# A change to a kernel

A Trainium2 kernel in raw Bass. Each change is traced through the code before it is run; then its result is given, and at the end why.

## The inputs

From the reference program:

~~~python
D_MODEL = 1024
BATCH = 1
SEQ = 512
DEPTH = 2
N_EVEN = (DEPTH + 1) // 2
N_ODD = DEPTH // 2
ALPHA = (2 * DEPTH) ** 0.25
BETA = (8 * DEPTH) ** -0.25
LN_EPS = 1e-5
SC_WIDTH = D_MODEL
SC_KERNEL = 3
SSM_INNER = D_MODEL
SSM_HEADDIM = 64
SSM_HEADS = SSM_INNER // SSM_HEADDIM
SSM_GROUPS = 2
SSM_STATE = 128
SSM_CONV = 4
SSM_CHUNK = 128
SSM_XBC = SSM_INNER + 2 * SSM_GROUPS * SSM_STATE
MIX0_IN = 3 * SC_WIDTH + SSM_INNER + SSM_XBC + SSM_HEADS
MIX0_OUT = SC_WIDTH + SSM_INNER
FOX_HEADS = 16
FOX_HEADDIM = D_MODEL // FOX_HEADS
FOX_WIDTH = FOX_HEADS * FOX_HEADDIM
FOX_IN = 3 * FOX_WIDTH + FOX_HEADS
FOX_BLOCK = 128
D_FF = 2816
FFN_KERNEL = 3
N_MIXERS = 2
N_ATTN_LAYERS = (DEPTH + N_MIXERS - 1) // N_MIXERS
N_GMLP_LAYERS = DEPTH // N_MIXERS
HEAD_DIM = 64
N_HEADS = D_MODEL // HEAD_DIM
N_KV_HEADS = N_HEADS // 4
KV_GROUP = N_HEADS // N_KV_HEADS
Q_WIDTH = N_HEADS * HEAD_DIM
KV_WIDTH = N_KV_HEADS * HEAD_DIM
QKV_WIDTH = Q_WIDTH + 2 * KV_WIDTH
GRID_W = 64
def setup_inputs(seed=0):
    out = dict(first_inputs(seed))
    for name, value in second_inputs(seed + 1).items():
        if name != "x":
            out[name + "_2"] = value
    return out
def setup_inputs(seed=0):
    import zlib
    import numpy as np
    out = dict(_drawn_inputs(seed))
    spreads = {}
    factors = {'ssm_conv_b': 8.0,
     'ssm_d': 3.624,
     'ssm_norm_g': 8.0,
     'ffn_conv_b': 8.0,
     'norm1_g_2': 3.237,
     'attn_q_norm_g_2': 8.0,
     'attn_k_norm_g_2': 8.0,
     'gmlp_b_in_2': 8.0,
     'gmlp_ln_g_2': 5.559,
     'gmlp_ln_b_2': 44.852,
     'gmlp_b_s_2': 5.918}
    for name, (base, spread) in spreads.items():
        noise = np.random.default_rng([zlib.crc32(name.encode()), seed]).standard_normal(out[name].shape)
        drawn = base * np.exp(spread * noise) if base else spread * noise
        out[name] = __import__('jax').numpy.asarray(drawn.astype(out[name].dtype))
    for name, factor in factors.items():
        out[name] = (out[name] * factor).astype(out[name].dtype)
    return out
~~~

## The kernel

This version passes the check below. Parts that the changes do not touch are left out, as marked.

~~~python
from contextlib import ExitStack
import numpy as np
import concourse.bass as bass
from concourse import mybir
F32 = mybir.dt.float32
F32R = mybir.dt.float32r
ALU = mybir.AluOpType
ACT = mybir.ActivationFunctionType
AX = mybir.AxisListType
P = 128
T = 512
NT = T // P
D = 1024
KD = D // P
HALF = 512
# ... lines 16 to 20 left out
HD = 64
# ... lines 22 to 45 left out
_n = 0
# ... lines 47 to 55 left out
_n = 0
for _name, _k in JIT:
    A0[_name] = _n
    _n += 2 * _k
# ... lines 60 to 65 stand in the diff
NRM_COUNT = {t: NRM_ORDER.index((t, 0)) + 1 for t in range(4)}
SMALL_AFTER, FORGET_AFTER, CUM_AFTER = 3, 8, 11
# ... lines 68 to 80 left out
def host_constants():
# ... lines 82 to 89 left out
    col = (t % 64 - 32).astype(np.float32)
# ... lines 91 to 103 left out
def build_in(ctx, nc, a, out):
# ... lines 105 to 122 left out
    xhi = take("xhi", [P, KD, T], F32R)
    xlo = take("xlo", [P, KD, T], F32R)
# ... lines 125 to 127 left out
    xres = take("xres", [P, NT, D])
# ... lines 129 to 134 left out
    def scratch(name, shape, kb, dt=F32):
        assert kb * KB + int(np.prod(shape[1:])) <= 32 * KB, name
        return at(name, shape, xt_at + 1024 * kb, dt)
# ... lines 138 to 149 left out
    modc = take("modc", [P, 2, 48])
    ccol = take("ccol", [P, KD])
    nscale = take("nscale", [P, 4, KD])
    stats = take("stats", [P, NT, 6, 6])
    mv = take("mv", [P, NT, 2])
    sumsq = take("sumsq", [P, NT, 2])
# ... lines 156 to 162 left out
    ps = ctx.enter_context(nc.psum_tensor("ps", [P, 8, 512], F32))
# ... lines 164 to 176 left out
    ssd_sq = arena("ssd_sq", [P, 2, HALF], 32)
    xdt = arena("xdt", [P, D], 40)
    xdd = arena("xdd", [P, D], 44)
    y_off = arena("y_off", [P, D], 76)
    prev = arena("prev", [P, D], 80)
    cbm = arena("cbm", [P, 2, P], 84)
    nrm = arena("nrm", [P, NT, D], 64)
    xf = arena("xf", [P, 2, T], 80)
    gb = actmem("gb", [P, 2, D], 0)
    gate = scratch("gate", [P, D], 0)
    junk = scratch("junk", [P, D], 4)
    gate_rows = nc.dram_tensor("gate_rows", (4, D), F32, kind="Internal").ap()
    hid_ff = arena("hid_ff", [P, NFF, T], 0)
    gt = arena("gt", [P, 2, T], 44)
    ut = arena("ut", [P, 2, T], 48)
    gs = arena("gs", [P, 2, T], 52)
    acc = arena("acc", [P, 48, P], 56)
    gb3 = arena("gb3", [P, 2, D], 44)
    ADA_N = 6 * D // 4
# ... lines 196 to 239 left out
    w_hi, w_lo = sem("w_hi"), sem("w_lo")
    unit_done = sem("unit_done")
# ... lines 242 to 249 left out
    res_add, gated = sem("res_add"), sem("gated")
    stat_done, aggr_done, sq_done, std_done, rstd_done = (
        sem("stat_done"), sem("aggr_done"), sem("sq_done"), sem("std_done"), sem("rstd_done"))
    nrm_done, xt_tp, xt_ev, xt_hi, xt_lo = (
        sem("nrm_done"), sem("xt_tp"), sem("xt_ev"), sem("xt_hi"), sem("xt_lo"))
# ... lines 255 to 265 left out
    ff_act, ff_dve = sem("ff_act"), sem("ff_dve")
    ada_in = [sem("ada_in0"), sem("ada_in1")]
    ada_acc, mod_tp, mod_sum, mod_done = sem("ada_acc"), sem("mod_tp"), sem("mod_sum"), sem("mod_done")
    fl_dve, fl_act, cum_mm, aug = sem("fl_dve"), sem("fl_act"), sem("cum_mm"), sem("aug")
    fqk_hi, fqk_lo, fv_ev, fv_ev_a, mask_ready = (
        sem(n) for n in ("fqk_hi", "fqk_lo", "fv_ev", "fv_ev_act", "mask_ready"))
# ... lines 272 to 279 left out
    relu_done, mlp_done = sem("relu_done"), sem("mlp_done")
# ... lines 281 to 289 left out
    blocks = [[("scw", a["sc_conv_w"][0].rearrange("k (c p) -> (k c) p", p=P), 24),
               ("ssmw", a["ssm_conv_w"][0].rearrange("k (c p) -> (k c) p", p=P), 48),
               ("ssmb", rows(a["ssm_conv_b"][0]), 12), ("normg", rows(a["ssm_norm_g"][0]), 8),
               ("n1g", a["norm1_g_2"].rearrange("l (c p) -> (l c) p", p=P), 16),
               ("n2g", a["norm2_g_2"].rearrange("l (c p) -> (l c) p", p=P), 16)]]
# ... lines 295 to 316 left out
    def col(name, i=0):
        if isinstance(i, int):
            return tab[:, TAB[name] + i:TAB[name] + i + 1]
        return tab[:, bass.ds(i + TAB[name], 1)]
# ... lines 321 to 498 left out
    def act_whi(act, start, e, j):
# ... lines 500 to 503 left out
        if not isinstance(u, int):
            act.wait_ge(unit_done, e + (start - RING + 1))
        elif u >= RING:
            act.wait_ge(unit_done, u - RING + 1)
        act.activation(whi[:, s], raw[:, s], ACT.Copy).then_inc(w_hi, 1)
    AHEAD = 3
    def bank_f(j):
        return 4 + j % 4
# ... lines 512 to 516 left out
    def act_table(act):
# ... lines 518 to 521 left out
        act.activation(tab[:, 4 * P:6 * P], ps[:, 1, 0:2 * P], ACT.Copy).then_inc(tab_ready, 1)
# ... lines 523 to 533 stand in the diff
        def tap(e, j):
            if not isinstance(e, int) or e:
                act_whi(act, S + AHEAD, e, j)
            act.wait_ge(unit_done, e + (S + 1))
# ... lines 538 to 563 left out
    def act_fv(act):
        S = U0["fv"]
# ... lines 566 to 570 left out
    def act_z(act):
        S = U0["z"]
# ... lines 573 to 589 left out
    def act_mix(act):
        S = U0["scp"]
# ... lines 592 to 603 left out
    def act_ssd_at(act, v):
# ... lines 605 to 631 left out
        if v in Y_AT:
            c = Y_AT.index(v)
            act.wait_ge(gt_u, c + 1)
            for g in range(2):
                act.activation(ssd_sq[:, g], xs_tok[:, c, g * HALF:(g + 1) * HALF], ACT.Square,
                               accum_out=sumsq[:, c, g:g + 1]).then_inc(gt_sq, 1)
# ... lines 638 to 650 left out
    def act_jit(act, name, src, after_h0=None, last=False, head=None):
        H, S, A = PAIRS[name], U0[name], A0[name]
# ... lines 653 to 656 left out
        def step(m0, k0, e, j, whi_too=True):
# ... lines 658 to 661 left out
        first = 2
        if head:
            head(act, split, step)
            first = 4
# ... lines 666 to 678 left out
    def act_next_whi(act, name, k):
        act_whi(act, END[name] + k, 0, 0)
    def act_sqrt_table(act, n):
        act.activation(warm[:, n:n + 1], eps_ln[:, 0:1], ACT.Sqrt)
    def load_gb(act, dst, g_ap, b_ap):
        act.dma_start(dst[:, 0], g_ap.to_broadcast([P, D])).then_inc(gb_in, 16)
        act.dma_start(dst[:, 1], b_ap.to_broadcast([P, D])).then_inc(gb_in, 16)
# ... lines 686 to 699 stand in the diff
            if lo == 10:
                act_first_splits(act, hid_ff)
            with act.Fori(lo, hi) as i:
                for b in range(2):
                    pr = i * 2 + b
                    act_whi(act, S + AHEAD, i * RING + 2 * b, 2 * b)
                    act.wait_ge(unit_done, i * RING + (S + 2 * b + 1))
                    act.activation(gt[:, b], ps[:, bank_f(2 * b)], ACT.Identity, scale=col(f"cw{L}_2g", pr),
                                   bias=col(f"cb{L}g", pr)).then_inc(ff_act, 1)
# ... lines 709 to 715 stand in the diff
                    act_whi(act, S + AHEAD, i * RING + 2 * b + 1, 2 * b + 1)
                    act.wait_ge(unit_done, i * RING + (S + 2 * b + 2))
                    if lo:
                        act.wait_ge(ff_dve, i * 10 + (FD + 5 * b - 5))
                    act.activation(ut[:, b], ps[:, bank_f(2 * b + 1)], ACT.Identity, scale=col(f"cw{L}_2u", pr),
                                   bias=col(f"cb{L}u", pr)).then_inc(ff_act, 1)
                    act.wait_ge(ff_dve, i * 10 + (FD + 5 * b + 2))
                    act.activation(gs[:, b], gt[:, b], ACT.Silu).then_inc(ff_act, 1)
    def act_fox_qk(act):
        S = U0["fqk"]
        for e in range(16):
            dst, scale = (qhi, HD ** -0.5) if e < 8 else (khi, 1.0)
            act_whi(act, S + AHEAD, e, e % RING)
            act.wait_ge(unit_done, S + e + 1)
            act.activation(dst[:, e % 8], ps[:, bank_f(e)], ACT.Copy, scale=scale).then_inc(fqk_hi, 1)
# ... lines 731 to 736 left out
    def act_attn(act, A, ptb, causal, hook=None, build=None):
# ... lines 738 to 747 left out
        for g in range(32 + LAG):
# ... lines 749 to 751 left out
            if g < 32:
                N = (QT[g % 4] + 1) * P if causal else T
                act.wait_ge(at_max, G + g + 1)
                for n in (2 * g, 2 * g + 1):
                    if n >= PSLOTS:
                        act.wait_ge(at_tp, B + n - PSLOTS + 1)
                    act.activation(pbuf[:, n % PSLOTS, 0:N], ps[:, n % 4, 0:N], ACT.Exp, bias=rowst[:, 0, n:n + 1],
                                   accum_out=rowst[:, 1, n:n + 1]).then_inc(at_exp, 1)
            if build:
                build(g)
    def act_square(act, s, h, tiles_ready):
        for t in range(NT):
            tiles_ready(t)
            if t:
                act.wait_ge(sq_done, 8 * s - 4 + 4 * h + t)
            act.activation(junk[:, h * HALF:(h + 1) * HALF], xres[:, t, h * HALF:(h + 1) * HALF], ACT.Square,
                           accum_out=sumsq[:, t, h:h + 1]).then_inc(sq_done, 1)
    def act_rms_std(act, s, t, scale, bias):
        act.activation(std2[:, t:t + 1], sumsq[:, t, 1:2], ACT.Sqrt, scale=scale, bias=bias).then_inc(rms_std, 1)
    def act_rms_tail(act, s, r, name, early):
        act_next_whi(act, name, 1)
# ... lines 773 to 780 stand in the diff
            act.wait_ge(sq_done, 8 * s + t + 1)
            act_rms_std(act, s, t, 1.0 / D, mv[:, t, 1:2])
    def act_double_tail(act, r, name):
        def square(t):
            act.wait_ge(res_done, 4 * r + t + 1)
            if t:
                act.wait_ge(sq_done, t)
            act.activation(junk[:], xres[:, t], ACT.Square, accum_out=sumsq[:, t, 1:2]).then_inc(sq_done, 1)
            act.wait_ge(sq_done, t + 1)
            act_rms_std(act, 0, t, 1.0 / D, eps_ln[:, 1:2])
        def norm(t, h):
            c = slice(h * HALF, (h + 1) * HALF)
            act.wait_ge(rms_rstd, t + 1)
            act.activation(nrm[:, t, c], xres[:, t, c], ACT.Copy, scale=rstd2[:, t:t + 1]).then_inc(nrm_done, 1)
# ... lines 795 to 810 left out
    def act_qkv(act):
        S = U0["qkv"]
# ... lines 813 to 815 left out
        for e in range(13):
            if e < 12:
                act_whi(act, S + AHEAD, e, e % 4)
            if e in (4, 8):
# ... lines 820 to 830 left out
                act.activation(hsum[:, 1, :, 0:nh], hsum[:, 0, :, 0:nh], ACT.Sqrt, scale=1.0 / HD,
                               bias=eps_ln[:, 1:2]).then_inc(q_std, 1)
# ... lines 833 to 849 left out
    def act_mlp(act, L):
        S = U0[f"mu{L}"]
        def unit(e, j):
            act_whi(act, S + AHEAD, e, j)
            act.wait_ge(unit_done, e + (S + 1))
            v = e + (32 * L - 1)
            if not isinstance(v, int) or v > 0:
                act.wait_ge(mlp_done, v)
            act.activation(relu[:, j % 2], ps[:, bank_f(j)], ACT.Relu).then_inc(relu_done, 1)
# ... lines 859 to 866 left out
    def act_gv(act):
        S = U0["gv"]
# ... lines 869 to 899 left out
    def act_gu(act):
        S = U0["gu"]
# ... lines 902 to 918 left out
    def gate_head(s):
        def head(act, split, step):
# ... lines 921 to 928 left out
            if s == 1 or s == 3:
                act.wait_ge(mlp_done, 32 if s == 1 else 64)
            act.wait_ge(unit_done, U0[("o", "md0", "go", "md1")[s]])
# ... lines 932 to 934 left out
    def _(act):
# ... lines 936 to 940 left out
        act.activation(ccol[:], tab[:, TAB["c"]:TAB["c"] + KD], ACT.Silu).then_inc(prep, 1)
# ... lines 942 to 954 stand in the diff
        act_fv(act)
        def beside_fox(g):
            if g == EARLY:
                act.wait_ge(unit_done, END["fv"])
                for t in range(2):
                    act.activation(vtok[:, t, HALF:], ps[:, 4 + t], ACT.Copy).then_inc(fv_ev_a, 1)
# ... lines 961 to 963 left out
        def fo_head(act, split, step):
            act.wait_ge(at_o, 6)
            step(2, 2, 0, 0)
            act.wait_ge(at_o, 8)
# ... lines 968 to 980 stand in the diff
        def beside(g):
# ... lines 982 to 987 left out
        for s, (name, src) in enumerate((("o", oT2), ("md0", hid_mlp), ("go", vg), ("md1", hid_mlp))):
# ... lines 989 to 996 left out
            def squares(h, r=r, s=s):
                act_square(act, s + 1, h, lambda t: act.wait_ge(res_add, 8 * r + 4 * h + t + 1))
            if name == "md1":
                act_jit(act, name, src, last=True, head=gate_head(s))
            else:
                act_jit(act, name, src, after_h0=lambda: squares(0), head=gate_head(s))
# ... lines 1003 to 1009 stand in the diff
        for k in range(KD):
            dve.wait_ge(xt_tp, k + 1)
# ... lines 1012 to 1022 stand in the diff
    def dve_xbc(dve):
        with dve.Fori(0, 3) as i:
            for j in range(4):
                c, src = cv0[:, j % 2], ps[:, bank_f(j)]
# ... lines 1027 to 1033 left out
    def dve_soft(dve, s_dve, s_act, base_mm, bias, positive, dst, beside=None):
# ... lines 1035 to 1076 left out
    def dve_mix(dve):
        S = U0["scp"]
# ... lines 1079 to 1174 left out
    def dve_jit(dve, name, src, after_h0, head=None, head_at=2, done=0):
# ... lines 1176 to 1181 left out
        first = done
        if head:
# ... lines 1184 to 1186 left out
            first = head_at
# ... lines 1188 to 1197 left out
    def dve_ln_tile(dve, r, h, t):
        x = xres[:, t, h * HALF:(h + 1) * HALF]
        n = 8 * r + 4 * h + t + 1
        dve.scalar_tensor_tensor(x, x, ALPHA, ps[:, 4 * h + t], ALU.mult, ALU.add).then_inc(res_add, 1)
        dve.wait_ge(res_add, n)
        dve.bn_stats(stats[:, t, h], x).then_inc(stat_done, 1)
    def dve_ln_half0(dve, r, name):
        dve.wait_ge(unit_done, U0[name] + PAIRS[name])
# ... lines 1206 to 1209 left out
    def dve_ln_moments(dve, r, name, t):
        wait_tile(dve, r, name, t)
        dve_ln_tile(dve, r, 1, t)
        dve.wait_ge(stat_done, 8 * r + 4 + t + 1)
        dve.bn_aggr(mv[:, t], stats[:, t, 0:2].rearrange("p a b -> p (a b)")).then_inc(aggr_done, 1)
    def dve_ln_inverse(dve, r, t):
        dve.wait_ge(std_done, NT * r + t + 1)
        dve.reciprocal(rstd[:, t:t + 1], std[:, t:t + 1]).then_inc(rstd_done, 1)
        dve.wait_ge(rstd_done, NT * r + t + 1)
    def dve_ln_tail(dve, r, name):
        def norm(t, h):
# ... lines 1221 to 1237 stand in the diff
            dve.scalar_tensor_tensor(xres[:, t], xres[:, t], mv[:, t, 0:1], gb3[:, 0], ALU.subtract, ALU.mult
                                     ).then_inc(res_mul, 1)
            dve.wait_ge(res_mul, NT * r + t + 1)
            dve.scalar_tensor_tensor(xres[:, t], xres[:, t], rstd[:, t:t + 1], gb3[:, 1], ALU.mult, ALU.add
                                     ).then_inc(res_done, 1)
        def inverse(t):
            dve.wait_ge(rms_std, t + 1)
            dve.reciprocal(rstd2[:, t:t + 1], std2[:, t:t + 1]).then_inc(rms_rstd, 1)
# ... lines 1246 to 1255 left out
    def dve_resid(dve, r, k):
        def scale(t):
            dve.tensor_tensor(xres[:, t], nrm[:, t], gb[:, 0], ALU.mult).then_inc(res_mul, 1)
        def shift(t):
            dve.wait_ge(res_mul, 4 * r + t + 1)
            dve.tensor_tensor(xres[:, t], xres[:, t], gb[:, 1], ALU.add).then_inc(res_done, 1)
        if k == 3:
            dve.wait_ge(gb_in, 32 * (r + 1))
            dve.wait_ge(nrm_done, 8 * r + 8)
            scale(0)
            scale(1)
        if k == 4:
            shift(0)
        if k == 5:
            scale(2)
        if k == 6:
            shift(1)
        if k == KD - 1:
            scale(3)
            shift(2)
            shift(3)
# ... lines 1277 to 1317 left out
        hi, lo, scale = (qhi, qlo, HD ** -0.5) if e < 8 else (khi, klo, 1.0)
# ... lines 1319 to 1375 left out
    def dve_gated_tile(dve, s, h, t):
        r, c, part = 4 + s, slice(h * HALF, (h + 1) * HALF), ps[:, 4 * h + t]
        dve.tensor_tensor(part, part, gate[:, c], ALU.mult).then_inc(gated, 1)
        dve.wait_ge(gated, 8 * s + 4 * h + t + 1)
        dve.tensor_tensor(xres[:, t, c], part, xres[:, t, c], ALU.add).then_inc(res_add, 1)
    def dve_gated_half0(dve, s, name):
        dve.wait_ge(unit_done, U0[name] + PAIRS[name])
# ... lines 1383 to 1385 left out
    def dve_rms_tail(dve, s, name):
        def inverse(t):
            dve.wait_ge(rms_std, 4 * (s + 1) + t + 1)
            dve.reciprocal(rstd[:, t:t + 1], std2[:, t:t + 1]).then_inc(rms_rstd, 1)
            dve.wait_ge(rms_rstd, 4 * (s + 1) + t + 1)
        def norm(t, h):
            c = slice(h * HALF, (h + 1) * HALF)
# ... lines 1393 to 1410 stand in the diff
            dve_gated_tile(dve, s, 1, t)
# ... lines 1412 to 1418 stand in the diff
                              ).then_inc(q_tab, 1)
# ... lines 1420 to 1470 left out
    def dve_mlp(dve, L):
        def unit(e, j):
            dve.wait_ge(relu_done, e + (32 * L + 1))
            dve.scalar_tensor_tensor(hid_mlp[:, bass.ds(e, 1)], ps[:, bank_f(j):bank_f(j) + 1], 0.0,
                                     relu[:, j % 2:j % 2 + 1], ALU.max, ALU.mult).then_inc(mlp_done, 1)
# ... lines 1476 to 1479 left out
    def dve_gm(dve):
        S = U0["gv"]
# ... lines 1482 to 1529 left out
    def _(dve):
# ... lines 1531 to 1535 left out
        dve.tensor_tensor(wf_lo_t[:], wf_raw[:], wf_hi_t[:].bitcast(F32), ALU.subtract).then_inc(wf_lo, 1)
# ... lines 1537 to 1543 left out
        dve.memset(mv[:], 0.0).then_inc(sc_step, 1)
# ... lines 1545 to 1556 stand in the diff
        for e in range(FORGET_AFTER):
# ... lines 1558 to 1566 left out
        def beside_fox(g):
            if g == EARLY:
                dve_fv(dve, 1, (2, 3))
            if g == 29:
                dve_first_splits(dve, "fo", oT1)
# ... lines 1572 to 1578 stand in the diff
        dve.wait_ge(mod_done, 2)
        for s in range(4):
            m0 = 24 * (s % 2) + 8
            g0 = TAB["n1g" if s % 2 == 0 else "n2g"] + 8 * (s // 2)
            dve.scalar_tensor_tensor(nscale[:, s], modc[:, s // 2, m0:m0 + KD], 1.0, tab[:, g0:g0 + KD], ALU.add, ALU.mult
# ... lines 1584 to 1595 left out
        for s, (name, src) in enumerate((("o", oT2), ("md0", hid_mlp), ("go", vg), ("md1", hid_mlp))):
# ... lines 1597 to 1600 left out
            if name == "md1":
                dve_mlp(dve, 1)
            dve_jit(dve, name, src, lambda: dve_gated_half0(dve, s, name), done=2)
            if name == "md1":
# ... lines 1605 to 1611 stand in the diff
        return pe.matmul(out, ll, rh, start=False, stop=stop)
    def pe_xt_block(pe, src, k, t):
        return pe.transpose(ps[:, k % 4, t * P:(t + 1) * P], src[:, t, k * P:(k + 1) * P], ident)
# ... lines 1615 to 1617 left out
    def pe_xt_first(pe):
# ... lines 1619 to 1621 left out
        for k in range(4):
            for t in range(NT):
                ins = pe_xt_block(pe, xres, k, t)
            ins.then_inc(xt_tp, 1)
        pe_busy(pe, KEEP_START[1])
    def pe_xt_tile(pe, q, t):
        if t == 0:
            pe.wait_ge(res_add, 8 * q - 4)
        pe.wait_ge(nrm_done, 8 * (q - 1) + NRM_COUNT[t])
        for k in range(4):
# ... lines 1632 to 1640 stand in the diff
    def pe_x_late(pe, k):
        pe.wait_ge(xb_in, 32)
        pe.wait_ge(xt_lo, k - 3)
        for t in range(NT):
            ins = pe_xt_block(pe, xres, k, t)
        ins.then_inc(xt_tp, 1)
    def pe_table(pe):
        pe.wait_ge(tab_in, TAB_LOADS)
        pe.wait_ge(xt_lo, 6)
        for b in range(NTAB):
# ... lines 1651 to 1657 stand in the diff
            return (w[:, slot].rearrange("p (k n) -> p k n", k=KD) for w in (whi, wlo))
        def unit(e, j):
            pe.wait_ge(w_lo, e + (S + 1))
            wh, wl = parts(j)
# ... lines 1662 to 1669 stand in the diff
                    if h == 0:
                        pe.wait_ge(w_lo, e + 1)
                    elif e == 2:
                        pe_table(pe)
                    wh, wl = parts(e)
                    for k in range(4 * h, 4 * h + 4):
                        if e == 0:
                            pe.wait_ge(xt_lo, k + 1)
                        ins = mm3(pe, ps[:, bank_f(e)], wh[:, k], wl[:, k], xhi[:, k], xlo[:, k], k == 0, k == KD - 1)
                    if h:
                        ins.then_inc(unit_done, 1)
                    elif e == 0:
# ... lines 1682 to 1698 stand in the diff
                after(e)
        if after:
            for e in range(RING, n):
                s, v = freed(e // RING, e % RING)
                pe.wait_ge(s, v)
                unit(e, e % RING)
                after(e)
        elif n // RING == 2:
            for e in range(RING, n):
                s, v = freed(1, e % RING)
                pe.wait_ge(s, v)
                unit(e, e % RING)
        else:
            with pe.Fori(1, n // RING) as i:
                for j in range(RING):
# ... lines 1714 to 1735 stand in the diff
            if h == 0:
                pe.wait_ge(aug, AUG)
            else:
                pe.wait_ge(fqk_lo, 16)
# ... lines 1740 to 1746 left out
    def pe_t_tail(pe, u0, a_pair, bank0, q):
        for t, i in ((0, 0), (1, 0), (0, 1), (1, 1), (2, 0), (2, 1), (3, 0), (3, 1)):
            u, s = u0 + i, (a_pair + i) % 2
            pe.wait_ge(w_lo, u + 1)
            pe.wait_ge(a_lo, a_pair + i + 1)
            wh = whi[:, u % RING].rearrange("p (k n) -> p k n", k=2)
            wl = wlo[:, u % RING].rearrange("p (k n) -> p k n", k=2)
            out, c = ps[:, bank0 + t], slice(t * P, (t + 1) * P)
            for k in range(2):
                pe.matmul(out, ahi[:, s, k, c], wh[:, k], start=False, stop=False, skip_group_check=True)
                pe.matmul(out, ahi[:, s, k, c], wl[:, k], start=False, stop=False, skip_group_check=True)
                ins = pe.matmul(out, alo[:, s, k, c], wh[:, k], start=False, stop=False, skip_group_check=True)
            if t == NT - 1:
# ... lines 1760 to 1769 stand in the diff
                pe_busy(pe, KEEP_BUSY[t])
    def pe_t_jit(pe, name, free, mid=None, head=None, q=None):
        H, S, A = PAIRS[name], U0[name], A0[name]
        for h in range(2):
            for s, v in free(h):
                pe.wait_ge(s, v)
            def unit(m0, e, j, first):
                pe.wait_ge(a_lo, e + (A + m0 + 1))
                s = (m0 + j) % 2
                pe_t_unit(pe, S + m0, e, j, 4 * h, ahi[:, s], alo[:, s], first)
            unit(h * H, 0, 0, True)
            if h:
                run(pe, H - 3, lambda e, j: unit(H + 1, e, j, False))
                pe_t_tail(pe, S + 2 * H - 2, A + 2 * H - 2, 4, q)
            elif head:
                unit(1, 0, 0, False)
                if mid:
                    mid(pe)
                unit(2, 0, 0, False)
                head(pe)
                run(pe, H - 3, lambda e, j: unit(3, e, j, False))
            else:
                run(pe, H - 1, lambda e, j: unit(1, e, j, False))
# ... lines 1793 to 1802 left out
    def pe_z(pe):
        S = U0["z"]
# ... lines 1805 to 1813 left out
    def pe_mix(pe):
        S = U0["scp"]
        pe.wait_ge(z_done, 4)
        for v in range(MIX):
# ... lines 1818 to 1822 left out
            wh, wl = (w[:, (S + v) % RING].rearrange("p (k n) -> p k n", k=KD) for w in (whi, wlo))
# ... lines 1824 to 1986 left out
    def pe_qkv(pe):
        S = U0["qkv"]
# ... lines 1989 to 2002 stand in the diff
        units(2, range(3))
# ... lines 2004 to 2026 left out
    def pe_mod(pe, L):
        pe.wait_ge(ada_acc, 32 * (L + 1))
        pe.wait_ge(ff_dve, 110 * (L + 1))
        for b in range(12):
            if b >= 4:
                pe.wait_ge(mod_sum, 12 * L + b - 3)
            for i in range(4):
                ins = pe.transpose(ps[:, 4 + b % 4, i * P:(i + 1) * P], acc[:, 4 * b + i], ident)
# ... lines 2035 to 2042 stand in the diff
            if cc >= 4:
                pe.wait_ge(gm_z, cc - 3)
            for t in range(NT):
                for r0, r1, g in gm_pieces(cc):
# ... lines 2047 to 2060 stand in the diff
                    if g % 4 == 3:
                        ins.then_inc(ws_tp, 1)
# ... lines 2063 to 2075 left out
        for e in range(NGM):
# ... lines 2077 to 2080 left out
            pe.wait_ge(w_lo, SU + e + 1)
            wh, wl = (w[:, (SU + e) % RING].rearrange("p (k n) -> p k n", k=KD) for w in (whi, wlo))
            for k in range(KD):
                ins = mm3(pe, ps[:, bank_f(e)], wh[:, k], wl[:, k], xhi[:, k], xlo[:, k], k == 0, k == KD - 1)
            ins.then_inc(unit_done, 1)
# ... lines 2086 to 2088 left out
    def _(pe):
        pe_xt_first(pe)
        pe_f(pe, "xbc", lambda i, j: (xbc_conv, i * 12 + (3 * j - 9)), q=0)
        pe.wait_ge(tab_ready, 2)
        pe_small(pe, 0)
        pe_z(pe)
# ... lines 2095 to 2122 stand in the diff
    nc = bacc.Bacc("TRN2", target_bir_lowering=False, num_devices=1)
    consts, cs, onehot = host_constants()
# ... lines 2125 to 2133 left out
~~~

## The check

Each version is built for the chip and then run in the instruction-level simulator with its race detector on. The run must end, and the outputs must be finite and agree with the reference within bounds. A version can fail by a data race, a semaphore race, a deadlock, NaN or inf, wrong values, a read of memory that it has not written, or a refusal by the build. The simulator fills memory that was never written with NaN and refuses most reads of bytes that still belong to an earlier tile. The race detector takes semaphore waits and drains, with what follows from them, as order. Queue order serves between TensorE's matmuls and transposes, except in the row-tile case below; on another engine it does not order a compute instruction's write after an earlier compute instruction's read, whatever the distance. It also counts as data races, when nothing orders them, two engines on one PSUM bank and 32-partition quadrant, reads included; two matmuls from different row tiles of one tiling mode into one bank and quadrant; and two Pool instructions in which different Q7 cores both read or both write the same 16 partitions, the cores being counted from each operand's start partition. A wait on an engine's compute instruction covers its earlier compute instructions. Most reads of SBUF or PSUM bytes last written under another tensor's name are refused, padding included.

## Change 1, to the kernel above

~~~diff
--- before.py
+++ after.py
@@ -60,6 +60,12 @@
 K_BUILDS, Q_FIRST, Q1_STEPS = 4, 2, 20
 EARLY = 2
 GU_SLOTS = 4
+PARTED = (1, 2, 3, 5, 6, 7)
+XT0 = [0]
+for _q in range(8):
+    XT0.append(XT0[-1] + (12 if _q in PARTED else 8))
+EV0 = [_n - 8 for _n in XT0]
+PART = (slice(0, 256), slice(256, 512))
 NRM_ORDER = ((0, 0), (1, 0), (0, 1), (2, 0), (3, 0), (1, 1), (2, 1), (3, 1))
 KEEP_BUSY = (0, 18, 0, 16)
 KEEP_START = (14, 24)
@@ -523,11 +529,23 @@
         act.wait_ge(small_in, 16 * 5)
         act.activation(wf_hi_t[:], wf_raw[:], ACT.Copy).then_inc(wf_hi, 1)
         act.wait_ge(tab_ready, 2)
-    def act_xt(act, q, scale, bias):
-        for k in range(KD):
-            act.wait_ge(xt_tp, KD * q + k + 1)
+    def norm_scale(s):
+        return lambda k: nscale[:, s, k:k + 1]
+    def norm_shift(s):
+        return lambda k: modc[:, s // 2, 24 * (s % 2) + k:24 * (s % 2) + k + 1]
+    def act_xt_part(act, q, scale, bias, h):
+        c = PART[h]
+        for k in range(4):
+            act.wait_ge(xt_tp, XT0[q] + 4 * h + k + 1)
             if k >= 2:
-                act.wait_ge(xt_lo, KD * q + k - 1)
+                act.wait_ge(xt_lo, XT0[q] + 4 * h + k - 1)
+            act.activation(xf[:, k % 2, c], ps[:, k, c], ACT.Identity, scale=scale(k), bias=bias(k)).then_inc(xt_ev, 1)
+    def act_xt(act, q, scale, bias, k0=0):
+        n = XT0[q] + (4 if k0 else 0)
+        for k in range(k0, KD):
+            act.wait_ge(xt_tp, n + k + 1)
+            if k >= 2:
+                act.wait_ge(xt_lo, n + k - 1)
             act.activation(xf[:, k % 2], ps[:, k % 4], ACT.Identity, scale=scale(k), bias=bias(k)).then_inc(xt_ev, 1)
     def act_xbc(act):
         S = U0["xbc"]
@@ -686,14 +704,18 @@
     def act_ln_std(act, r, t):
         act.wait_ge(aggr_done, NT * r + t + 1)
         act.activation(std[:, t:t + 1], mv[:, t, 1:2], ACT.Sqrt, bias=eps_ln[:, 0:1]).then_inc(std_done, 1)
-    def act_ln_tail(act, r, name, g_ap, b_ap):
+    def act_ln_tail(act, r, name, g_ap, b_ap, scale, bias):
         act_next_whi(act, name, 1)
         act_sqrt_table(act, r)
-        for t in range(NT):
-            act_ln_std(act, r, t)
-            if t == 1:
-                act_next_whi(act, name, 2)
+        act_ln_std(act, r, 0)
+        act_ln_std(act, r, 1)
+        act_xt_part(act, r + 1, scale, bias, 0)
+        act_ln_std(act, r, 2)
+        act_next_whi(act, name, 2)
+        act_ln_std(act, r, 3)
         load_gb(act, gb, g_ap, b_ap)
+        act_xt_part(act, r + 1, scale, bias, 1)
+        act_xt(act, r + 1, scale, bias, 4)
     def act_ffn(act, L):
         S, FA, FD = U0[f"up{L}"], 66 * L, 110 * L
         for lo, hi, ada in FFN_PARTS:
@@ -709,7 +731,7 @@
                     if ada:
                         for s in range(2):
                             if lo == 0:
-                                act.wait_ge(xt_lo, KD * (2 * L + 2))
+                                act.wait_ge(xt_lo, XT0[2 * L + 2])
                             if lo or b:
                                 act.wait_ge(ada_acc, i * 4 + (32 * L + 2 * b + s - 1))
                             act.dma_start(adaraw[s][:], w_ada[L][:, bass.ds(i, 1), 2 * b + s]).then_inc(ada_in[s], 16)
@@ -773,8 +795,10 @@
         act_sqrt_table(act, 3 + s)
         act.wait_ge(half_sq, s)
         for t in range(NT):
-            if t == 2 and early:
-                act_next_whi(act, name, 2)
+            if t == 2:
+                if early:
+                    act_next_whi(act, name, 2)
+                act_xt_part(act, r + 1, norm_scale(s), norm_shift(s), 0)
             act.wait_ge(res_add, 8 * r + 4 + t + 1)
             act.wait_ge(sq_done, 8 * s + t)
             act.activation(junk[:, HALF:], xres[:, t, HALF:], ACT.Square, accum_out=sumsq[:, t, 1:2]).then_inc(sq_done, 1)
@@ -942,13 +966,13 @@
         act_z(act)
         act_mix(act)
         act_jit(act, "out0", ya_yb, head=act_out0_head)
-        act_ln_tail(act, 0, "out0", a["ln_mix_g"][0:1], a["ln_mix_b"][0:1])
-        act_xt(act, 1, lambda k: col("lnm0g", k), lambda k: col("lnm0b", k))
+        act_ln_tail(act, 0, "out0", a["ln_mix_g"][0:1], a["ln_mix_b"][0:1],
+                    lambda k: col("lnm0g", k), lambda k: col("lnm0b", k))
         act_ffn(act, 0)
         act_jit(act, "dn0", hid_ff, head=ffn_head(0))
-        act_ln_tail(act, 1, "dn0", a["ln_ffn_g"][0:1], a["ln_ffn_b"][0:1])
+        act_ln_tail(act, 1, "dn0", a["ln_ffn_g"][0:1], a["ln_ffn_b"][0:1],
+                    lambda k: col("lnf0g", k), lambda k: col("lnf0b", k))
         act.dma_start(wf_raw[:], w_fox[:, :, 3 * D:3 * D + 16]).then_inc(small_in, 16)
-        act_xt(act, 2, lambda k: col("lnf0g", k), lambda k: col("lnf0b", k))
         act.wait_ge(small_in, 16 * 6)
         act.activation(wf_hi_t[:], wf_raw[:], ACT.Copy).then_inc(wf_hi, 1)
         act_fox_qk(act)
@@ -968,13 +992,11 @@
             step(3, 3, 0, 0)
         act_attn(act, 0, ptb1, True, hook=beside_fox)
         act_jit(act, "fo", oT1, head=fo_head)
-        act_ln_tail(act, 2, "fo", a["ln_mix_g"][1:2], a["ln_mix_b"][1:2])
-        act_xt(act, 3, lambda k: col("lnm1g", k), lambda k: col("lnm1b", k))
+        act_ln_tail(act, 2, "fo", a["ln_mix_g"][1:2], a["ln_mix_b"][1:2],
+                    lambda k: col("lnm1g", k), lambda k: col("lnm1b", k))
         act_ffn(act, 1)
         act_jit(act, "dn1", hid_ff, head=ffn_head(1))
         act_double_tail(act, 3, "dn1")
-        norm_scale = lambda s: (lambda k: nscale[:, s, k:k + 1])
-        norm_shift = lambda s: (lambda k: modc[:, s // 2, 24 * (s % 2) + k:24 * (s % 2) + k + 1])
         act_xt(act, 4, norm_scale(0), norm_shift(0))
         act_next_whi(act, "dn1", 2)
         act_qkv(act)
@@ -1003,7 +1025,8 @@
                 act_rms_tail(act, s + 1, r, name, early=name != "md0")
                 if name == "md0":
                     act.dma_start(wsraw[:], a["gmlp_w_s_2"][0].rearrange("g p q -> p g q")).then_inc(ws_in, 16)
-                act_xt(act, 5 + s, norm_scale(s + 1), norm_shift(s + 1))
+                act_xt_part(act, 5 + s, norm_scale(s + 1), norm_shift(s + 1), 1)
+                act_xt(act, 5 + s, norm_scale(s + 1), norm_shift(s + 1), 4)
                 if name == "md0":
                     act_next_whi(act, name, 2)
     def dve_x_first(dve):
@@ -1012,11 +1035,21 @@
             dve.tensor_copy(xhi[:, k], ps[:, k % 4]).then_inc(xt_hi, 1)
             dve.wait_ge(xt_hi, k + 1)
             dve.tensor_tensor(xlo[:, k], ps[:, k % 4], xhi[:, k].bitcast(F32), ALU.subtract).then_inc(xt_lo, 1)
-    def dve_xt(dve, q, resid=None):
-        for k in range(KD):
-            dve.wait_ge(xt_ev, KD * (q - 1) + k + 1)
+    def dve_xt_part(dve, q, h):
+        c = PART[h]
+        for k in range(4):
+            dve.wait_ge(xt_ev, EV0[q] + 4 * h + k + 1)
+            dve.tensor_copy(xhi[:, k, c], xf[:, k % 2, c]).then_inc(xt_hi, 1)
+            dve.wait_ge(xt_hi, XT0[q] + 4 * h + k + 1)
+            dve.tensor_tensor(xlo[:, k, c], xf[:, k % 2, c], xhi[:, k, c].bitcast(F32), ALU.subtract).then_inc(xt_lo, 1)
+    def dve_xt(dve, q, resid=None, k0=0):
+        n = 4 if k0 else 0
+        if resid is not None:
+            dve_resid(dve, resid, 3)
+        for k in range(k0, KD):
+            dve.wait_ge(xt_ev, EV0[q] + n + k + 1)
             dve.tensor_copy(xhi[:, k], xf[:, k % 2]).then_inc(xt_hi, 1)
-            dve.wait_ge(xt_hi, KD * q + k + 1)
+            dve.wait_ge(xt_hi, XT0[q] + n + k + 1)
             dve.tensor_tensor(xlo[:, k], xf[:, k % 2], xhi[:, k].bitcast(F32), ALU.subtract).then_inc(xt_lo, 1)
             if resid is not None:
                 dve_resid(dve, resid, k)
@@ -1221,17 +1254,19 @@
             c = slice(h * HALF, (h + 1) * HALF)
             dve.tensor_scalar(nrm[:, t, c], xres[:, t, c], mv[:, t, 0:1], rstd[:, t:t + 1], ALU.subtract, ALU.mult
                               ).then_inc(nrm_done, 1)
+        for h in range(2):
+            dve_ln_moments(dve, r, name, h and 3)
+            if not h:
+                dve_ln_moments(dve, r, name, 1)
+            for t in (2 * h, 2 * h + 1):
+                dve_ln_inverse(dve, r, t)
+                norm(t, 0)
+            if not h:
+                dve_ln_moments(dve, r, name, 2)
+            dve_xt_part(dve, r + 1, h)
         for t in range(NT):
-            dve_ln_moments(dve, r, name, t)
-            if t:
-                dve_ln_inverse(dve, r, t - 1)
-                norm(t - 1, 0)
-            if t == 2:
-                norm(0, 1)
-        dve_ln_inverse(dve, r, 3)
-        norm(3, 0)
-        for t in range(1, NT):
             norm(t, 1)
+        dve_xt(dve, r + 1, resid=r, k0=4)
     def dve_double_tail(dve, r, name):
         def affine(t):
             dve_ln_inverse(dve, r, t)
@@ -1393,18 +1428,24 @@
             dve.tensor_scalar(nrm[:, t, c], xres[:, t, c], rstd[:, t:t + 1], None, ALU.mult).then_inc(nrm_done, 1)
         dve.wait_ge(sq_done, 8 * (s + 1))
         dve.tensor_scalar(mv[:, :, 1], sumsq[:, :, 0], 1.0 / D, EPS, ALU.mult, ALU.add).then_inc(half_sq, 1)
-        for t in range(NT):
+        def tile(t):
             wait_tile(dve, 4 + s, name, t)
             dve_gated_tile(dve, s, 1, t)
-            if t:
-                inverse(t - 1)
-                norm(t - 1, 0)
-            if t == 2:
-                norm(0, 1)
-        inverse(3)
-        norm(3, 0)
-        for t in range(1, NT):
+        tile(0)
+        tile(1)
+        for t in range(2):
+            inverse(t)
+            norm(t, 0)
+        tile(2)
+        dve_xt_part(dve, 5 + s, 0)
+        tile(3)
+        for t in range(2, 4):
+            inverse(t)
+            norm(t, 0)
+        dve_xt_part(dve, 5 + s, 1)
+        for t in range(NT):
             norm(t, 1)
+        dve_xt(dve, 5 + s, k0=4)
     def dve_last_tail(dve, s, name):
         for t in range(NT):
             wait_tile(dve, 4 + s, name, t)
@@ -1412,7 +1453,7 @@
     def dve_qkv(dve):
         n = 0
         dve.wait_ge(qkg_in, 48)
-        dve.wait_ge(xt_lo, 40)
+        dve.wait_ge(xt_lo, XT0[5])
         for z in range(2):
             g2 = qkg[:, z].rearrange("p (d e) -> p d e", e=2)
             dve.tensor_tensor(gcs[:, z, :, 0], cs[:, :, 0], qkg[:, z].unsqueeze(1).to_broadcast([P, NT, HD]), ALU.mult
@@ -1545,12 +1586,10 @@
         dve_mix(dve)
         dve_jit(dve, "out0", ya_yb, lambda: dve_ln_half0(dve, 0, "out0"), head=dve_gate_norm, done=2)
         dve_ln_tail(dve, 0, "out0")
-        dve_xt(dve, 1, resid=0)
         dve_ffn(dve, 0)
         dve.wait_ge(ff_dve, 110)
         dve_jit(dve, "dn0", hid_ff, lambda: dve_ln_half0(dve, 1, "dn0"), head=lambda dve: dve_mod(dve, 0), head_at=4, done=2)
         dve_ln_tail(dve, 1, "dn0")
-        dve_xt(dve, 2, resid=1)
         dve.wait_ge(wf_hi, 2)
         dve.tensor_tensor(wf_lo_t[:], wf_raw[:], wf_hi_t[:].bitcast(F32), ALU.subtract).then_inc(wf_lo, 1)
         dve_fox_hot(dve)
@@ -1572,7 +1611,6 @@
         dve_attn(dve, 0, oT1, ptb1, True, hook=beside_fox)
         dve_jit(dve, "fo", oT1, lambda: dve_ln_half0(dve, 2, "fo"), done=2)
         dve_ln_tail(dve, 2, "fo")
-        dve_xt(dve, 3, resid=2)
         dve_ffn(dve, 1)
         dve.wait_ge(ff_dve, 220)
         dve_jit(dve, "dn1", hid_ff, lambda: dve_ln_half0(dve, 3, "dn1"), head=lambda dve: dve_mod(dve, 1), head_at=4, done=2)
@@ -1605,7 +1643,6 @@
                 dve_last_tail(dve, s, name)
             else:
                 dve_rms_tail(dve, s, name)
-                dve_xt(dve, 5 + s)
     def mm3(pe, out, lh, ll, rh, rl, start, stop):
         pe.matmul(out, lh, rh, start=start, stop=False)
         pe.matmul(out, lh, rl, start=False, stop=False)
@@ -1632,9 +1669,19 @@
             ins = pe_xt_block(pe, nrm, k, t)
             if t == NT - 1:
                 ins.then_inc(xt_tp, 1)
+    def pe_xt_part(pe, q, h):
+        if h == 0:
+            pe.wait_ge(res_add, 8 * q - 4)
+        pe.wait_ge(nrm_done, 8 * (q - 1) + 2 * h + 2)
+        for k in range(4):
+            if h:
+                pe.wait_ge(xt_ev, EV0[q] + k + 1)
+            for t in (2 * h, 2 * h + 1):
+                ins = pe_xt_block(pe, nrm, k, t)
+            ins.then_inc(xt_tp, 1)
     def pe_xt_late(pe, q, k):
         pe.wait_ge(nrm_done, 8 * q)
-        pe.wait_ge(xt_ev, KD * (q - 1) + k - 3)
+        pe.wait_ge(xt_ev, EV0[q] + (4 if q in PARTED else 0) + k - 3)
         for t in range(NT):
             ins = pe_xt_block(pe, nrm, k, t)
         ins.then_inc(xt_tp, 1)
@@ -1651,7 +1698,7 @@
             ins = pe.transpose(ps[:, b // 4, (b % 4) * P:(b % 4 + 1) * P], tabraw[:, b], ident)
             if b in (3, 5):
                 ins.then_inc(tab_tp, 1)
-    def pe_f(pe, name, freed, q=None, first=(), after=None):
+    def pe_f(pe, name, freed, q=None, after=None):
         S, n = U0[name], NUNITS[name]
         def parts(j):
             slot = (S + j) % RING
@@ -1662,8 +1709,6 @@
             for k in range(KD):
                 ins = mm3(pe, ps[:, bank_f(j)], wh[:, k], wl[:, k], xhi[:, k], xlo[:, k], k == 0, k == KD - 1)
             ins.then_inc(unit_done, 1)
-        for s, v in first:
-            pe.wait_ge(s, v)
         if q == 0:
             for h in range(2):
                 for e in range(3):
@@ -1682,17 +1727,37 @@
                         for k in range(4, KD):
                             pe_x_late(pe, k)
         elif q is not None:
-            for k in range(KD):
-                pe.wait_ge(xt_lo, KD * q + k + 1)
+            def product(e, k, c, stop=False):
+                wh, wl = parts(e)
+                out, rh, rl = ps[:, bank_f(e), c], xhi[:, k, c], xlo[:, k, c]
+                pe.matmul(out, wh[:, k], rh, start=k == 0 and c is PART[0], stop=False, skip_group_check=True)
+                pe.matmul(out, wh[:, k], rl, start=False, stop=False, skip_group_check=True)
+                return pe.matmul(out, wl[:, k], rh, start=False, stop=stop, skip_group_check=True)
+            for h in range(2):
+                for k in range(4):
+                    pe.wait_ge(xt_lo, XT0[q] + 4 * h + k + 1)
+                    for e in range(2):
+                        if not h and k == 0:
+                            pe.wait_ge(w_lo, S + e + 1)
+                            pe.wait_ge(res_add, 8 * q - 3 + e)
+                        product(e, k, PART[h])
+                if h:
+                    for k in range(4, KD):
+                        pe_xt_late(pe, q, k)
+                for k in range(4):
+                    if not h and k == 0:
+                        pe.wait_ge(w_lo, S + 3)
+                        pe.wait_ge(res_add, 8 * q - 1)
+                    if not h and k == 3:
+                        pe_xt_part(pe, q, 1)
+                    product(2, k, PART[h])
+            for k in range(4, KD):
+                pe.wait_ge(xt_lo, XT0[q] + 4 + k + 1)
                 for e in range(3):
-                    if k == 0:
-                        pe.wait_ge(w_lo, S + e + 1)
-                    wh, wl = parts(e)
-                    ins = mm3(pe, ps[:, bank_f(e)], wh[:, k], wl[:, k], xhi[:, k], xlo[:, k], k == 0, k == KD - 1)
+                    ins = product(e, k, slice(0, T), k == KD - 1)
                     if k == KD - 1:
                         ins.then_inc(unit_done, 1)
-                if k < 4:
-                    pe_xt_late(pe, q, k + 4)
+            pe.wait_ge(res_add, 8 * q)
         for e in range(0 if q is None else 3, RING):
             unit(e, e)
             if after:
@@ -1714,22 +1779,25 @@
                     s, v = freed(i, j)
                     pe.wait_ge(s, v)
                     unit(i * RING + j, j)
-    def pe_t_unit(pe, start, e, j, bank0, lh, ll, first, blocks=None):
+    def pe_t_unit(pe, start, e, j, bank0, lh, ll, first, blocks=None, tiles=range(NT), done=True, mid=None):
         slot = (start + j) % RING
         pe.wait_ge(w_lo, e + (start + 1))
         wh = whi[:, slot].rearrange("p (k n) -> p k n", k=2)
         wl = wlo[:, slot].rearrange("p (k n) -> p k n", k=2)
         for k in range(2):
+            if mid and k:
+                mid()
             if blocks is not None:
                 pe.wait_ge(xt_lo, blocks + k + 1)
-            for t in range(NT):
+            for t in tiles:
                 out = ps[:, bank0 + t]
                 st = first and k == 0
                 c = slice(t * P, (t + 1) * P)
                 pe.matmul(out, lh[:, k, c], wh[:, k], start=st, stop=False, skip_group_check=True)
                 pe.matmul(out, lh[:, k, c], wl[:, k], start=False, stop=False, skip_group_check=True)
                 ins = pe.matmul(out, ll[:, k, c], wh[:, k], start=False, stop=False, skip_group_check=True)
-        ins.then_inc(unit_done, 1)
+        if done:
+            ins.then_inc(unit_done, 1)
     def pe_fv(pe):
         S = U0["fv"]
         for h in range(2):
@@ -1760,10 +1828,10 @@
                 ins.then_inc(unit_done, 1)
             elif i:
                 ins.then_inc(tile_done, 1)
-            if q and q != 4 and t == 2 and i:
-                pe_xt_tile(pe, q, 0)
-        if q:
-            for t in range(0 if q == 4 else 1, NT):
+            if q in PARTED and (t, i) == ((2, 1) if q < 4 else (3, 0)):
+                pe_xt_part(pe, q, 0)
+        if q == 4:
+            for t in range(NT):
                 pe_xt_tile(pe, q, t)
                 if t == 1:
                     pe.wait_ge(res_add, 8 * q - 3)
@@ -1989,14 +2057,14 @@
         def units(h, js):
             for j in js:
                 pe_t_unit(pe, S + 4 * h, j, j, 4 * ((h + 1) % 2), xhi[:, 2 * j:2 * j + 2], xlo[:, 2 * j:2 * j + 2], j == 0,
-                          blocks=None if h else 32 + 2 * j)
+                          blocks=None if h else XT0[4] + 2 * j)
         pe.wait_ge(res_add, 32)
         for j in range(4):
             units(0, [j])
             if j == 0:
                 for k in range(4, KD):
                     pe_xt_late(pe, 4, k)
-        pe.wait_ge(xt_ev, 32)
+        pe.wait_ge(xt_ev, EV0[5])
         units(1, range(4))
         pe.wait_ge(q_step, 5 * 3 + 1)
         pe.wait_ge(v_ev, 4)
@@ -2035,8 +2103,8 @@
             ins.then_inc(mod_tp, 1)
     def pe_gm(pe):
         S, SU = U0["gv"], U0["gu"]
-        def unit(e0, j, b, blocks=None):
-            pe_t_unit(pe, S, e0 + j, j, 4 * b, xhi[:, 2 * j:2 * j + 2], xlo[:, 2 * j:2 * j + 2], j == 0, blocks=blocks)
+        def unit(e0, j, b, **kw):
+            pe_t_unit(pe, S, e0 + j, j, 4 * b, xhi[:, 2 * j:2 * j + 2], xlo[:, 2 * j:2 * j + 2], j == 0, **kw)
         def spatial(cc):
             if cc == 0:
                 pe.wait_ge(gv_nrm, 4)
@@ -2047,14 +2115,19 @@
                     ins = pe.matmul(ps[r0:r1, cc % 4, t * P:(t + 1) * P], vg[:, cc, t * P + r0:t * P + r1], wsT[:, g],
                                     start=True, stop=True)
             ins.then_inc(gm_mm, 1)
+        pe.wait_ge(res_add, 46)
+        unit(0, 0, 1, blocks=XT0[6], tiles=(0, 1), done=False)
+        unit(0, 1, 1, blocks=XT0[6] + 2, tiles=(0, 1), done=False, mid=lambda: pe_xt_part(pe, 6, 1))
         pe.wait_ge(res_add, 48)
-        for j in range(4):
-            unit(0, j, 1, blocks=48 + 2 * j)
-            if j == 0:
-                for k in range(4, KD):
-                    pe_xt_late(pe, 6, k)
+        unit(0, 0, 1, blocks=XT0[6] + 4, tiles=(2, 3))
+        for k in range(4, KD):
+            pe_xt_late(pe, 6, k)
+        unit(0, 1, 1, blocks=XT0[6] + 6, tiles=(2, 3))
+        for j in range(1, 4):
+            if j > 1:
+                unit(0, j, 1, blocks=XT0[6] + 4 + 2 * j)
             if j == 1:
-                pe.wait_ge(xt_ev, 48)
+                pe.wait_ge(xt_ev, EV0[7])
                 pe.wait_ge(ws_in, 16)
                 for g in range(GM_GROUPS):
                     ins = pe.transpose(ps[:, g // 4, (g % 4) * P:(g % 4 + 1) * P], wsraw[:, g], ident)
@@ -2095,28 +2168,27 @@
         pe_mix(pe)
         pe_t_jit(pe, "out0", q=1, free=lambda h: ((ssd_y, 14),) if h == 0 else ((gt_ev, 8),),
                  mid=lambda pe: pe_gate_tp(pe, 0), head=lambda pe: pe_gate_tp(pe, 4))
-        pe_f(pe, "up0", lambda i, j: (ff_dve, i * 10 + (5 * (j // 2) - 10 + 2 + 2 * (j % 2))), q=1, first=((res_add, 8),))
-        pe_t_jit(pe, "dn0", q=2, free=lambda h: ((xt_ev, 8),) if h == 0 else ((mod_done, 1),),
+        pe_f(pe, "up0", lambda i, j: (ff_dve, i * 10 + (5 * (j // 2) - 10 + 2 + 2 * (j % 2))), q=1)
+        pe_t_jit(pe, "dn0", q=2, free=lambda h: ((xt_ev, EV0[2]),) if h == 0 else ((mod_done, 1),),
                  head=lambda pe: pe_mod(pe, 0))
-        pe_f(pe, "fqk", lambda i, j: (fqk_lo, i * 4 + (j - 3)), q=2, first=((res_add, 16),),
+        pe_f(pe, "fqk", lambda i, j: (fqk_lo, i * 4 + (j - 3)), q=2,
              after=lambda e: pe_forget(pe, e))
         pe_fv(pe)
         pe_attn(pe, 0, ptb1, True, scores_fox, lambda h, c: vtok[:, c, h * HD:(h + 1) * HD], begun=EARLY)
         pe_t_jit(pe, "fo", q=3, free=lambda h: ((at_exp, 64),) if h == 0 else ((at_pt_a, 32), (at_pt_d, 32), (at_o, 8)))
-        pe_f(pe, "up1", lambda i, j: (ff_dve, i * 10 + (110 + 5 * (j // 2) - 10 + 2 + 2 * (j % 2))), q=3,
-             first=((res_add, 24),))
-        pe_t_jit(pe, "dn1", q=4, free=lambda h: ((xt_ev, 24),) if h == 0 else ((mod_done, 2),),
+        pe_f(pe, "up1", lambda i, j: (ff_dve, i * 10 + (110 + 5 * (j // 2) - 10 + 2 + 2 * (j % 2))), q=3)
+        pe_t_jit(pe, "dn1", q=4, free=lambda h: ((xt_ev, EV0[4]),) if h == 0 else ((mod_done, 2),),
                  head=lambda pe: pe_mod(pe, 1))
         pe_qkv(pe)
         pe_attn(pe, 1, ptb2, False, scores_gqa, lambda h, c: v2[:, c, (h // 4) * HD:(h // 4 + 1) * HD],
                 build=lambda g: pe_build_at(pe, g))
         pe_t_jit(pe, "o", q=5, free=lambda h: ((at_exp, 128),) if h == 0 else ((at_o, 16), (at_pt_a, 64), (at_pt_d, 64)))
-        pe_f(pe, "mu0", lambda i, j: (mlp_done, i * 4 + (j - 3)), q=5, first=((res_add, 40),))
-        pe_t_jit(pe, "md0", q=6, free=lambda h: ((xt_ev, 40),) if h == 0 else ((mlp_done, 32),))
+        pe_f(pe, "mu0", lambda i, j: (mlp_done, i * 4 + (j - 3)), q=5)
+        pe_t_jit(pe, "md0", q=6, free=lambda h: ((xt_ev, EV0[6]),) if h == 0 else ((mlp_done, 32),))
         pe_gm(pe)
         pe_t_jit(pe, "go", q=7, free=lambda h: ((gm_z, NGM),) if h == 0 else ((gu_ev, NGM),))
-        pe_f(pe, "mu1", lambda i, j: (mlp_done, i * 4 + (j + 29)), q=7, first=((res_add, 56),))
-        pe_t_jit(pe, "md1", free=lambda h: ((xt_ev, 56),) if h == 0 else ((mlp_done, 64),))
+        pe_f(pe, "mu1", lambda i, j: (mlp_done, i * 4 + (j + 29)), q=7)
+        pe_t_jit(pe, "md1", free=lambda h: ((xt_ev, EV0[8]),) if h == 0 else ((mlp_done, 64),))
 def kernel(**inputs):
     import concourse.bacc as bacc
     from concourse.bass_utils import run_bass_kernel_spmd
~~~

### Trace

1. Hunks in order.
 - Constants: `PARTED`, `XT0`, `EV0`, `PART`.
 - ACT: `act_xt_part` and `act_xt` with `k0` (`xf`, banks 0-3, `xt_tp`, `xt_lo`, `xt_ev`); `act_ln_tail` interleaves parts; `act_ffn` wait renumbered; `act_rms_tail` runs part 0 at `t == 2`; calls moved.
 - DVE: `dve_xt_part` and `dve_xt` (`xhi`, `xlo`, `xt_hi`, `xt_lo`); `dve_ln_tail`, `dve_rms_tail` reordered; `dve_qkv` wait; calls removed.
 - PE: `pe_xt_part`, `pe_xt_late`, `pe_f` with `product` by column part; `pe_t_unit` options; `pe_t_tail` hook; `pe_qkv`, `pe_gm`, free waits renumbered.

2. Counts. `XT0` = 0, 8, 20, 32, 44, 52, 64, 76, 88. `EV0` = -8, 0, 12, 24, 36, 44, 56, 68, 80. A parted q gives four `xt_tp` for part 0, four for part 1 and four late, which is 12. ACT and DVE also make 12 each. For q=4 the four tiles plus late blocks give 8, with base 44. `EV0[5]` = 44 is reached after q=4: 36 + 8. The totals agree.

3. Can ACT overwrite `xf` too early? In part h at k=2 the wait is `XT0[q] + 4h + 1`, the lo of k=0, the same slot. The late block k=4 waits `XT0[q] + 7`, part 1's k=2, slot 0; k=5 waits +8. At k=0 of part 1 any reads of `xf` columns 256:512 by a previous q are DVE's and precede the `nrm_done` that PE waited on. Closed.

4. Banks 0-3. `pe_xt_part(q, 0)` waits `res_add >= 8q-4`, all four half-0 tiles evacuated, and `nrm_done >= 8(q-1)+2`, which are `norm(0,0)` and `norm(1,0)`. Part 1 waits for `xt_ev` at `EV0[q]+k+1`, ACT's read of that bank. Late k=4 waits `EV0[q]+5`, part 1's k=0. Each overwritten bank has been read.

5. Banks 4-6 in `pe_f`. Product e=0 waits `8q-3`, tile 0 added; e=1 waits `8q-2`; e=2 waits `8q-1`. Bank 7 is reached after `res_add >= 8q`. The start flag is set only at k=0, part 0. The Trainium skill's PSUM page says that this clears the bits over the whole bank, so part 1's first product overwrites and later ones add. Sums are sound.

6. Deadlock in the LN tail? PE needs `nrm_done` +2 before part 0. DVE issues moments 0 and 1, inverse and norm of both, then moments 2, then part 0. Moments 2 needs PE's (2,1) unit, issued before the q<4 hook. ACT gives std 0 and 1 before its part 0. Part 1 needs only `norm(2,0)`, `norm(3,0)`; late needs `8q`, fed by four `norm(t,1)`. PE's `8q-1` wait needs tile 2 only. In the rms tail `tile(2)` precedes DVE's part 0, and PE's hook is after (3,0). No cycle appears.

7. `pe_gm`: `res_add >= 46` gives tiles 0 and 1 of q=6. Pair 0 and pair 1 use tiles 0,1; part 1 is transposed between k=0 and k=1 of pair 1. Then 48 is awaited. Block waits are 64+1 to 64+4, then 64+5 onward; late blocks wait up to 76. Consistent.

8. Who owns the bytes of `xhi` while the tails run? `scratch` places tensors at `xt_at + 1024 * kb`, with a bound of `32 * KB`. `xhi` is 8 × 512 fp32 = 16 KiB per partition and `xlo` the same, together exactly 32 KiB. The assignment of `xt_at` is in left-out lines, but the name and size agree with the `xhi`/`xlo` pair. On that reading `gate` at 0, 4 KiB, covers `xhi[:, 0:2]`; `junk` at 4, 4 KiB, covers `xhi[:, 2:4]`. `junk[:, HALF:]` is bytes 6144-8191, which is `xhi[:, 3]`.

9. Did the old order respect that? Old `dve_rms_tail` ran all four tiles, with `gate` reads, and all norms; `dve_xt` came afterwards. Each xhi write then followed `xt_ev`, and ACT's `act_xt` came after its last `junk` write in queue order. The overlap was safe.

10. New order for s=0, q=5 (tail of `o`). ACT at t=2 runs `act_xt_part(... , 0)`, with its last `xt_ev` at `EV0[5]+4` = 48, then waits `res_add >= 8 * r + 4 + t + 1` and `sq_done >= 8 * s + t`, and writes `junk[:, HALF:]`, all of `xhi[:, 3]`. DVE waits for `xt_ev` 48 and does `dve.tensor_copy(xhi[:, k, c], ...)` at k=3, columns 0:256. Is either after the other? The `res_add` for tile 2 was posted before DVE's part 0, and ACT's `xt_lo` wait at k=3 is for `XT0[5]+2`, which covers k=1 only. ACT's `sq_done` wait is on its own work. Nothing orders the two writes in bytes 6144-7167. PE also reads `xhi[:, 3]` in `product` while ACT's t=3 square writes it.

11. The gate has the same trouble. DVE's part 0 writes `xhi[:, 1, 0:256]`, bytes 2048-3071, and then `tile(3)` reads `gate[:, 512:1024]`, bytes 2048-4095. That read finds bytes last written as `xhi`, a refusal by itself, but it comes after all of DVE's part 0, later than the step 10 pair.

12. Do the LN tails meet this earlier? `act_ln_tail` and `dve_ln_tile` use `std`, `stats`, `mv`, `xres`, with no `gate` or `junk`. `act_double_tail` uses `junk`, but q=4 is not parted. So the first rms tail, that of `o`, is the first place.

13. Weighing: handshakes, banks and accumulation close. The early `xhi` writes while `junk` and `gate` are live do not. The unordered ACT and DVE writes hold on every schedule and are met before the foreign-name read in `tile(3)`. The remaining doubt is the unseen `xt_at`, and which of the two faults is reported. The forecast is a data race.

Verdict before the run: it fails with a data race (chance of passing: 12 in 100).

### Result

The version failed with a data race.

~~~text
RaceCondition: Single-core race (core 0)
WRITE(xhi_52) without proper synchronization with prior op WRITE(junk_101) which is Activation instruction #1020, but this WRITE is only synchronized with Activation instructions through #1019.
Prior Instruction I-4270 : ACT Activation wait:S[sq_done]>=10 out=[dt.float32@junk_101_set+512:[[1024, 128], [1, 512]], dt.float32@sumsq_70_set+5:[[8, 128], [1, 1]]] in=[dt.float32@xres_56_set+2560:[[4096, 128], [1, 512]], 0, 1, 0] func=ActivationFunctionType.Square  update:S[sq_done]++1
Current Instruction I-8149 : DVE TensorCopy wait:S[xt_ev]>=48 out=[dt.float32r@xhi_52_set+1536:[[4096, 128], [1, 256]]] in=[dt.float32@xf_98_set+512:[[1024, 128], [1, 256]]]  update:S[xt_hi]++1
~~~

## Trying a fix

Step 10 found this: I-4270 is ACT's tile-2 square writing `junk` from 512, I-8149 is DVE's k=3 `xhi` copy at 1536, behind `xt_ev` 48, with no order between them. The repair needs tail scratch outside blocks 0 to 3, and step 11's `gate` half too.

~~~diff
--- before.py
+++ after.py
@@ -192,4 +192,6 @@
     gate = scratch("gate", [P, D], 0)
     junk = scratch("junk", [P, D], 4)
+    junk_h1 = scratch("junk_h1", [P, HALF], 8)
+    gate_h1 = scratch("gate_h1", [P, HALF], 10)
     gate_rows = nc.dram_tensor("gate_rows", (4, D), F32, kind="Internal").ap()
     hid_ff = arena("hid_ff", [P, NFF, T], 0)
@@ -802,5 +804,5 @@
             act.wait_ge(res_add, 8 * r + 4 + t + 1)
             act.wait_ge(sq_done, 8 * s + t)
-            act.activation(junk[:, HALF:], xres[:, t, HALF:], ACT.Square, accum_out=sumsq[:, t, 1:2]).then_inc(sq_done, 1)
+            act.activation(junk_h1[:], xres[:, t, HALF:], ACT.Square, accum_out=sumsq[:, t, 1:2]).then_inc(sq_done, 1)
             act.wait_ge(sq_done, 8 * s + t + 1)
             act_rms_std(act, s, t, 1.0 / D, mv[:, t, 1:2])
@@ -1409,7 +1411,7 @@
                 pv_out(g // 4 - 1)
         pv_out(7)
-    def dve_gated_tile(dve, s, h, t):
+    def dve_gated_tile(dve, s, h, t, row=None):
         r, c, part = 4 + s, slice(h * HALF, (h + 1) * HALF), ps[:, 4 * h + t]
-        dve.tensor_tensor(part, part, gate[:, c], ALU.mult).then_inc(gated, 1)
+        dve.tensor_tensor(part, part, gate[:, c] if row is None else row, ALU.mult).then_inc(gated, 1)
         dve.wait_ge(gated, 8 * s + 4 * h + t + 1)
         dve.tensor_tensor(xres[:, t, c], part, xres[:, t, c], ALU.add).then_inc(res_add, 1)
@@ -1428,8 +1430,10 @@
             dve.tensor_scalar(nrm[:, t, c], xres[:, t, c], rstd[:, t:t + 1], None, ALU.mult).then_inc(nrm_done, 1)
         dve.wait_ge(sq_done, 8 * (s + 1))
+        dve.tensor_copy(gate_h1[:], gate[:, HALF:])
         dve.tensor_scalar(mv[:, :, 1], sumsq[:, :, 0], 1.0 / D, EPS, ALU.mult, ALU.add).then_inc(half_sq, 1)
+        dve.wait_ge(half_sq, s + 1)
         def tile(t):
             wait_tile(dve, 4 + s, name, t)
-            dve_gated_tile(dve, s, 1, t)
+            dve_gated_tile(dve, s, 1, t, gate_h1[:])
         tile(0)
         tile(1)
~~~

The tail squares now land in `xhi[:, 4]` and the copied gate half in `xhi[:, 5]`. DVE rewrites those only in the late blocks, after `rms_std` and `gated` have covered their last uses. The `half_sq` wait covers the copy, and its count `s + 1` matches the ACT wait. No semaphore is added and both tensors stay inside 32 KiB. The remaining risks are an unseen scratch tensor still live at 8 to 12 KiB, and a later fault hidden so far. Chance of passing: 72 in 100.

The patched version passed the check.

The run confirms the new layout: the reported race is gone, and nothing that it hid shows. The patched version was not run on a chip. The patch cures the fault and keeps both early parts; it gives up nothing of the change, but adds a DVE copy and a `half_sq` wait per tail. That 8 to 12 KiB is free during the tails rested on left-out lines. No run tested the `gate_h1` hunks alone.

## Why change 1 failed

The deciding rule is the check's: a wait on an engine's compute instruction covers that instruction and the earlier compute instructions on its engine, not a later one. ACT issues the square after the activation whose `xt_ev` DVE waits for. Before the change, `act_xt` and `dve_xt` came after all four squares, and that protected these bytes.

A chip would be harmed, by the code (not run). The t=3 square waits for tile 3's `res_add`, which DVE issues after part 0. PE's `product(2, 3, PART[0])` follows `pe_xt_part(pe, q, 1)`, whose norms wait for that square's `rms_std`. PE therefore reads squares as `xhi[:, 3, 0:256]`.

The trace in hindsight. The forecast was right, and step 10 decided it and holds. Step 8 rested on the left-out `xt_at`, and the later steps on it; the reported pair of tensors and offsets fits that layout and settles the doubt. Step 11's fault follows from the code but was not reached in the failing run. The patched version lacks it: `tile(3)` reads `gate_h1`, which lies on `xhi[:, 5]`, and DVE writes that block only in the late blocks, after `tile(3)`.

To carry over. When a change starts writing a buffer earlier, list every scratch tensor aliased onto it and check that each one's last write and read of the bytes in question are ordered before the new write, by waits or drains, directly or through a chain of them.
